# A change to a kernel

A Trainium2 kernel in raw Bass. Each change is traced through the code before it is run; then its result is given, and at the end why.

## The inputs

From the reference program:

~~~python
D_MODEL = 1024
BATCH = 1
SEQ = 256
DEPTH = 2
EPS = 1e-5
HEAD_DIM = 64
SSD_HEADS = 8
SSD_WIDTH = SSD_HEADS * HEAD_DIM
SSD_GROUPS = 2
SSD_STATE = 128
SSD_CHUNK = 128
CONV_K = 4
XBC_WIDTH = SSD_WIDTH + 2 * SSD_GROUPS * SSD_STATE
MOBA_HEADS = 4
MOBA_WIDTH = MOBA_HEADS * HEAD_DIM
MOBA_BLOCK = 256
MOBA_TOPK = 3
MOBA_QBLOCK = 64
SWA_HEADS = 4
SWA_KV_HEADS = 2
SWA_WIDTH = SWA_HEADS * HEAD_DIM
SWA_KV_WIDTH = SWA_KV_HEADS * HEAD_DIM
SWA_WINDOW = 128
SWA_BLOCK = 128
MIX_WIDTH = SSD_WIDTH + MOBA_WIDTH + SWA_WIDTH
N_IN = SSD_WIDTH + XBC_WIDTH + SSD_HEADS + 3 * MOBA_WIDTH + SWA_WIDTH + 2 * SWA_KV_WIDTH
PEER_HEADS = 8
PEER_TOPK = 16
PEER_NKEYS = 128
PEER_EXPERTS = PEER_NKEYS * PEER_NKEYS
PEER_DKEY = 256
PEER_HALF = PEER_DKEY // 2
PEER_CHUNK = 128
NSA_HEADS = 8
NSA_HEAD_DIM = 64
NSA_KV_HEADS = 2
NSA_GROUP = NSA_HEADS // NSA_KV_HEADS
NSA_WIDTH = NSA_HEADS * NSA_HEAD_DIM
KV_WIDTH = NSA_KV_HEADS * NSA_HEAD_DIM
CMP_LEN = 32
CMP_STRIDE = 16
def setup_inputs(seed=0):
    out = dict(first_inputs(seed))
    for name, value in second_inputs(seed + 1).items():
        if name != "x":
            out[name + "_2"] = value
    return out
def setup_inputs(seed=0):
    import zlib
    import numpy as np
    out = dict(_drawn_inputs(seed))
    spreads = {}
    factors = {'norm2_g': 2.884,
     'conv_b': 4.935,
     'ssd_norm_g': 3.953,
     'moba_norm_g': 4.514,
     'swa_sinks': 3.444,
     'swa_norm_g': 4.372,
     'ffn1_pre_g_2': 2.911,
     'ffn1_post_g_2': 3.714,
     'nsa_out_g_2': 3.427,
     'ret_gn_g_2': 6.096,
     'mix_post_g_2': 3.098,
     'xa_pre_g_2': 3.483,
     'xa_post_g_2': 3.343,
     'ffn2_pre_g_2': 5.3,
     'ffn2_post_g_2': 7.359}
    for name, (base, spread) in spreads.items():
        noise = np.random.default_rng([zlib.crc32(name.encode()), seed]).standard_normal(out[name].shape)
        drawn = base * np.exp(spread * noise) if base else spread * noise
        out[name] = __import__('jax').numpy.asarray(drawn.astype(out[name].dtype))
    for name, factor in factors.items():
        out[name] = (out[name] * factor).astype(out[name].dtype)
    return out
~~~

## The kernel

This version passes the check below. Parts that the changes do not touch are left out, as marked.

~~~python
from contextlib import ExitStack
import concourse.bass as bass
import numpy as np
from concourse import mybir
F32 = mybir.dt.float32
F32R = mybir.dt.float32r
BF16 = mybir.dt.bfloat16
U32 = mybir.dt.uint32
ALU = mybir.AluOpType
ACT = mybir.ActivationFunctionType
AX = mybir.AxisListType
P = 128
DEPTH = 2
D = 1024
T = 256
TT = T // P
KC = D // P
NBLK = 512
TILE = KC * NBLK
RING = 4
ADA_DVE = 6
PART = TILE // 2
# ... lines 23 to 28 left out
PH, PK, NKEYS = 8, 16, 128
PROWS = 3
PCOLS = PROWS * PK + 4 * (PK - PROWS)
TURNS = NKEYS // 4
GROUPS = T // 8
CHOOSE = 10
LEAD = 2 * CHOOSE + 1
# ... lines 36 to 45 stand in the diff
FC = D_FF // P
NSA_H, NSA_G = 8, 2
NCMP = (T - 32) // 16 + 1
JP = 16
NORMS_1 = (2 * DEPTH - 1) * TT
RH = 4
XH = 4
C_ID, C_STRICT, C_KEEP, C_CAUS, C_BAND, C_IOTA, C_END = np.cumsum([0, 128, 128, 384, 256, 384, 128]).tolist()
# ... lines 54 to 63 left out
        self.tile_base = tiles_before
# ... lines 65 to 69 left out
        self.tiles = {}
        self.parts = {}
        self.last_part = {}
    def fill(self, name, n, bank=None, times=1, parts=0, of=None, last=None, start=0):
# ... lines 74 to 91 left out
def plan_first(before=None):
# ... lines 93 to 106 left out
    def late(*tiles):
        for j in tiles if not before else ():
            p.fill("late", 1, start=j)
# ... lines 110 to 130 left out
    p.fill("sO", 1)
# ... lines 132 to 141 stand in the diff
    p.fill("U", 1, bank=0, times=TURNS, parts=1)
    p.fill("U", 1, bank=1, times=TURNS, parts=1, start=1)
    if before:
        p.fill("Ux0", 1, bank=1, times=TURNS - AHEAD, parts=1)
    for n, (layer, t, u) in enumerate(expert_order()):
        if before and layer == 0 and u == 1 and t >= AHEAD:
            p.fill("Ux1", 1, bank=3 - t, parts=1, start=t)
# ... lines 149 to 158 stand in the diff
    p.fill_base = [c + b for c, b in zip(before.fill_count, before.fill_base)]
# ... lines 160 to 216 left out
class At:
    def __init__(self, plan, l, banks_filled, banks_emptied, tiles_landed, tiles_used, ps, ring, part):
        self.plan, self.l, self.part = plan, l, part
        self.bf, self.be, self.tl, self.tu = banks_filled, banks_emptied, tiles_landed, tiles_used
        self.ps, self.ring = ps, ring
    def bank(self, name, i=0):
        return self.ps[:, self.plan.fills[name, i][0], :]
# ... lines 224 to 229 left out
    def filled(self, name, i=0, it=0):
# ... lines 231 to 233 left out
        return self.bf[b], self.l * self.plan.fill_count[b] + it + (self.plan.fill_base[b] + n + 1)
    def emptied(self, name, i=0, it=0):
        b, n = self._use(name, i, it)
        return self.be[b], n + 2
    def fill_sem(self, name, i=0):
# ... lines 239 to 261 stand in the diff
    def __init__(self, turn, n, sems):
# ... lines 263 to 269 left out
    def upper_free(self):
        return self.sems["upper_used"], self._count(0)
# ... lines 272 to 275 left out
    def lower_free(self):
        return self.sems["parts_done"], self._count(0)
    def lower(self):
        return self.sems["lower_ready"], self._count(RAW)
    def done(self):
        return self.sems["parts_done"], self._count(SPLIT)
# ... lines 282 to 287 left out
def two_mixers_and_peer_then_nsa_retention_memory(nc, a, out, gates_dram, mem_dram, ada_dram):
    firsts = [plan_first()]
# ... lines 290 to 292 left out
    with ctx:
        def sb(name, n, dt=F32):
            return ctx.enter_context(nc.sbuf_tensor(name, [P, n], dt))
        def sem(name):
            return ctx.enter_context(nc.semaphore(name))
        ring_at = -(-nc.sbuf_base // 32) * 32
        ring = ctx.enter_context(nc.sbuf_tensor("weights", [P, RING, TILE], F32))
        work_at = -(-nc.sbuf_base // 32) * 32
        work = sb("work", 16384)
        scr_at = -(-nc.sbuf_base // 32) * 32
        scr = sb("scr", 6144)
        mod_at = -(-nc.sbuf_base // 32) * 32
        mod = sb("mod", 6 * D)
# ... lines 306 to 311 left out
        cst = sb("cst", C_END)
# ... lines 313 to 322 left out
        upper_ready, upper_used = sem("upper_ready"), sem("upper_used")
        lower_ready, parts_done = sem("lower_ready"), sem("parts_done")
# ... lines 325 to 332 left out
        def S(name):
            if name not in signals:
                signals[name] = sem(name)
            return signals[name]
        def expert_part(l, it, n):
            return Part(it + (firsts[l].turn_base + firsts[l].turns - TURNS), n, piece_sems)
        def part(plan, l, name, i, after=0):
            return Part(l * plan.turns + plan.turn_base, plan.parts[name, i] + after, piece_sems)
# ... lines 341 to 348 left out
        zeros = caus[:, P:2 * P]
        iota = cst[:, C_IOTA:C_IOTA + P]
        def view(buf, at_, n, pat=None, **kw):
            v = buf[:, at_:at_ + n]
            return v.rearrange(pat, **kw) if pat else v
# ... lines 354 to 365 left out
        xs = view(scr, 0, 1024, "p (a n) -> p a n", a=TT)
        xdt = view(scr, 1024, 1024, "p (a n) -> p a n", a=TT)
        Aseg = view(scr, 2048, 768, "p (b n) -> p b n", b=2)
        tmpA = view(work, 0, 1024, "p (b n) -> p b n", b=2)
        tmpX = view(scr, 2048, 2048, "p (a n) -> p a n", a=TT)
# ... lines 371 to 382 stand in the diff
        cand = view(work, 8192, 16 * PCOLS, "p (g n) -> p g n", g=16)
# ... lines 384 to 386 left out
        V16 = view(scr, 0, 512, "p (g k) -> p g k", g=32)
# ... lines 388 to 411 left out
        lower = parts_at("weights_lower", [P, 2, PART], ring_at + 4 * 3 * TILE)
# ... lines 413 to 417 left out
        hid_up = parts_at("hidden_upper", [P, 2, 2, T], h_at)
        hid_lo = parts_at("hidden_lower", [P, 2, 2, T], h_at + 4 * 4 * T)
# ... lines 420 to 466 left out
        EPS1_COL, EPS2_COL = st[:, 320:321], st[:, 321:322]
# ... lines 468 to 475 left out
        def _(sp):
# ... lines 477 to 479 left out
            def load_raw(plan, l, src):
                for (name, i), n in plan.parts.items():
                    e = part(plan, l, name, i)
# ... lines 483 to 485 left out
            k = at(firsts[0], 0)
# ... lines 487 to 493 stand in the diff
            def load_late(s):
                if s >= LATE_BUFS:
                    sp.wait_ge(S("late_used"), s - LATE_BUFS + 1)
                sp.dma_start(late_sub(s), a["ada_l"][s]).then_inc(late_landed[s % LATE_BUFS], 16)
# ... lines 498 to 502 left out
            sp.sem_inc(S("held"), 1)
            for l in range(DEPTH):
# ... lines 505 to 531 left out
                        sp.dma_start(ada_bias_row[0:1, :], a["ada_b"][1:2, tile * NBLK:(tile + 1) * NBLK])\
# ... lines 533 to 536 left out
                def keep_row(tile):
                    sp.wait_ge(*k.emptied("row", tile))
# ... lines 539 to 541 left out
                for n, (layer, t, u) in enumerate(expert_order()):
                    e = expert_part(l, 0, n)
# ... lines 544 to 550 stand in the diff
                            if ada_sub_step(s) + 4 == n:
# ... lines 552 to 565 left out
            sp.wait_ge(S("col_in"), 16 * (1 + DEPTH))
            sp.wait_ge(S("rows_in"), 32 * (DEPTH + 1))
            sp.wait_ge(S("second_done"), DEPTH + 1)
# ... lines 569 to 571 left out
        def _(g):
            for b in range(8):
                g.sem_inc(banks_emptied[b], 1)
            for s in range(RING):
                g.sem_inc(tiles_used[s], 1)
            g.sem_inc(S("first_done"), 1)
            g.sem_inc(S("second_done"), 1)
            g.sem_inc(lower_ready, RAW)
            g.sem_inc(upper_used, SPLIT)
# ... lines 581 to 587 stand in the diff
                g.wait_ge(*part(firsts[l], 0, "wq", 7).lower())
# ... lines 589 to 595 left out
        def _(pe):
# ... lines 597 to 606 left out
                    pe.sem_inc(S("held"), 1)
# ... lines 608 to 616 left out
            def scaled_transposes(k, name, value, busy=0, src=x, signal="diag"):
                if busy:
                    keep_busy(k, name, busy)
                for t in range(TT):
                    pe.wait_ge(S(signal), value + (t + 1))
                    pe.sem_inc(S("held"), 1)
                    for i in range(4):
                        if t == 0:
                            pe.wait_ge(*k.free(name, i))
                        for e in range(2):
                            c = 2 * i + e
                            m = mm(k.bank(name, i)[:, (2 * e + t) * P:(2 * e + t + 1) * P],
                                   src[:, t, c * P:(c + 1) * P], diag[:, t, :], start=True, stop=True,
                                   skip_group_check=True)
# ... lines 631 to 706 left out
                pe.sem_inc(S("held"), 1)
# ... lines 708 to 794 left out
            for l in range(DEPTH):
                k = at(firsts[l], 0)
                def late_sum(*tiles):
                    for j in tiles if l == 0 else ():
                        s = KC * j + KC
                        pe.wait_ge(S("late_used"), s)
                        pe.wait_ge(*k.free("late", j))
                        mm(k.bank("late", j), ones, late_acc[j], start=True, stop=True)\
                            .then_inc(k.fill_sem("late", j), 1)
# ... lines 804 to 812 left out
                        pe.sem_inc(S("held"), 1)
# ... lines 814 to 891 left out
                for i in range(ATT_H):
                    pe.wait_ge(*k.emptied("sPT", i))
# ... lines 894 to 897 left out
                m.then_inc(k.fill_sem("sO"), 1)
# ... lines 899 to 905 left out
                pe.drain().then_inc(k.fill_sem("y", 0), 1)
                pe.drain().then_inc(k.fill_sem("y", 1), 1)
                for i in range(4):
# ... lines 909 to 914 stand in the diff
                    parts_by_feature(k, 0, "wq", i, src=hT1, fresh=(k, "h2T", "upper1", l * 12 + 8))
                for i in range(8):
                    pe.wait_ge(*k.emptied("wq", i))
                for i in range(8):
                    t, hp = i // 4, i % 4
                    pe.wait_ge(*k.free("s", i))
                    for j in range(4):
                        c = 4 * hp + j
                        key = colp[:, K1["k1" if j % 2 == 0 else "k2"]:][:, 0:P]
# ... lines 924 to 930 stand in the diff
                        by_feature(expert_part(l, 0, n), k.bank("U", u), hT1)
# ... lines 932 to 935 left out
                def ada_rows(n):
                    for tile in range(ADA_TILES if l + 1 < DEPTH else 0):
                        if ada_sub_step(KC * tile + KC - 1) + 2 == n:
                            pe.wait_ge(*k.free("row", tile))
                            pe.wait_ge(S("ada_used"), KC * tile + KC)
                            mm(k.bank("row", tile)[0:1, :], ones[:, 0:1], ada_acc[tile % 2], start=True, stop=True,
                               skip_group_check=True).then_inc(k.fill_sem("row", tile), 1)
# ... lines 943 to 946 left out
                for i in range(2):
# ... lines 948 to 951 left out
                    m.then_inc(k.fill_sem("eT", i), 1)
                def gate_group(i):
                    pe.wait_ge(S("hot"), l * GROUPS + (i + 1))
                    for j in range(2):
# ... lines 956 to 959 left out
                        m.then_inc(k.fill_sem("G", j), 1)
# ... lines 961 to 965 left out
# ... lines 966 to 971 stand in the diff
                    def one_pass(src, w):
                        for c in range(2):
                            for t_ in range(TT):
                                for dh in range(2):
                                    m = mm(k.bank("acc", 2 * t_ + dh), src[:, u, c, t_ * P:(t_ + 1) * P],
                                           w[:, c, dh * NBLK:(dh + 1) * NBLK], start=False, stop=False,
                                           skip_group_check=True)
# ... lines 979 to 984 stand in the diff
                    one_pass(hid_up, lo).then_inc(parts_done, 1)
                for n in range(2 * AHEAD, EXPERTS):
# ... lines 987 to 995 stand in the diff
# ... lines 996 to 998 left out
                    for nb in range(2):
                        parts_by_token(k, l, f + "d", 6 * nb, 2 * nb, tiles=6, chunks=FC, src=hid2,
# ... lines 1001 to 1072 left out
                pe.sem_inc(S("held"), 1)
# ... lines 1074 to 1135 left out
                pe.sem_inc(S("held"), 1)
                for i in range(4):
                    pe.wait_ge(*k.emptied("xv", i))
                pe.sem_inc(S("held"), 1)
# ... lines 1140 to 1142 left out
                    pe.sem_inc(S("held"), 1)
# ... lines 1144 to 1156 left out
                for i in range(XH):
                    pe.wait_ge(*k.emptied("xPT", i))
                    pe.wait_ge(*k.free("xO", i))
                    for e in range(2):
                        for c in range(2):
                            v0 = i * 2 * P + e * P
                            m = mm(k.bank("xO", i)[:, e * T:(e + 1) * T], vx[:, c, v0:v0 + P],
                                   PTx[:, i, c * T:(c + 1) * T], start=(c == 0), stop=(c == 1),
                                   skip_group_check=True)
# ... lines 1166 to 1170 left out
        def _(act):
# ... lines 1172 to 1175 left out
            def square_sum(src, junk, col):
                f(junk, src, ACT.Square, scale=float(D) ** -0.5, accum_out=SS[:, col:col + 1])\
                    .then_inc(S("square"), 1)
            def sqrt_table():
                f(stat(322, 1), EPS1_COL, ACT.Sqrt)
            def deviation(n, src, bias, scale=1.0):
                act.drain()
                f(RR[:, n:n + 1], SS[:, src:src + 1], ACT.Sqrt, bias=bias, scale=scale).then_inc(S("deviation"), 1)
# ... lines 1184 to 1199 left out
            def parts_ahead(plan, l, name, first_, n):
                for i in range(first_, first_ + n):
                    if plan.parts[name, i] + SPLIT < len(plan.parts):
                        upper_part(part(plan, l, name, i, after=SPLIT))
            def upper_tokens(k, name, signal, banks=range(4), to=hT_up):
                for i in banks:
                    act.wait_ge(*k.filled(name, i))
                    f(to[:, 2 * i:2 * i + 2, :].rearrange("p c t -> p (c t)"), k.bank(name, i), ACT.Copy)\
# ... lines 1208 to 1214 stand in the diff
            f(cT, craw, ACT.Silu).then_inc(S("cond"), 1)
# ... lines 1216 to 1234 left out
            for l in range(DEPTH):
# ... lines 1236 to 1246 left out
                def late_take(*tiles):
                    for j in tiles if l == 0 else ():
                        c = ADA_BACK[j]
                        take(k, "late", j, mod[:, c * NBLK:(c + 1) * NBLK])
# ... lines 1251 to 1254 left out
                def ahead(name, first_, n=1):
                    parts_ahead(firsts[l], 0, name, first_, n)
# ... lines 1257 to 1314 left out
                upper_tokens(k, "yT", "upper1", (2, 3))
# ... lines 1316 to 1322 stand in the diff
                    deviation(t, t, EPS1_COL)
# ... lines 1324 to 1327 left out
                for n in range(SPLIT):
# ... lines 1329 to 1335 stand in the diff
                        act.wait_ge(S("gated"), l * (2 * TURNS) + (2 * (t - AHEAD) + 2))
# ... lines 1337 to 1358 left out
                    act.sem_inc(S("held"), 1)
# ... lines 1360 to 1400 left out
                if l + 1 < DEPTH:
                    for t in range(TT):
                        act.wait_ge(S("x_peer"), l * TT + (t + 1))
                        square_sum(x[:, t, :], tmpX[:, t, :], t)
                        deviation(t, t, EPS1_COL)
                    act.wait_ge(S("first_done"), l + 2)
# ... lines 1407 to 1427 stand in the diff
                k = at(second, l)
                def upper_gains(name, g0):
                    for i in range(4):
                        act.wait_ge(*k.filled(name, i))
                        act.sem_inc(S("held"), 1)
                        for c in (2 * i, 2 * i + 1):
                            m = f(hT2[0][:, c, :], k.bank(name, i)[:, (c % 2) * T:(c % 2 + 1) * T], ACT.Copy,
                                  scale=colp[:, g0 + c:g0 + c + 1])
# ... lines 1436 to 1445 stand in the diff
                        act.sem_inc(S("held"), 1)
                        m = f(dst[:, 2 * i + e, :], k.bank(name, 2 * i + e)[:, 0:T], ACT.Copy, **kw)
                    m.then_inc(S(signal), 1)
                def after(n, name, i, factor):
                    if i == 2:
                        act.wait_ge(S("first_half"), (l * 4 + (n + 1)) * TT)
                        act.sem_inc(S("held"), 1)
# ... lines 1453 to 1455 left out
                        act.wait_ge(*k.filled(name, i))
# ... lines 1457 to 1464 stand in the diff
                act.sem_inc(S("held"), 1)
                def ffn(name, n):
                    upper_gains(name + "T", K2[name])
                    if name == "f1":
                        upper_part(part(second, l, "f1gu", 1))
                    else:
                        for i in range(4):
                            act.wait_ge(*k.emptied("f2T", i))
# ... lines 1473 to 1475 left out
                    for i in range(0, FC, 2):
                        j = i // 2
                        past = n // 3 * (FC // 2) + j
                        def first_halves(dst, part_):
                            for e in range(2):
                                act.wait_ge(*k.filled(name + "gu", 2 * part_ + e))
                                act.sem_inc(S("held"), 1)
# ... lines 1483 to 1490 left out
                        act.sem_inc(S("held"), 1)
# ... lines 1492 to 1499 left out
                        after(n, name + "d", i, 0.5)
# ... lines 1501 to 1507 stand in the diff
# ... lines 1508 to 1514 left out
                for t in range(TT):
                    act.wait_ge(*k.filled("nsv", t))
                    act.sem_inc(S("held"), 1)
# ... lines 1518 to 1554 left out
                for i in range(4):
# ... lines 1556 to 1562 stand in the diff
                    take(k, "xv", i, vx[:, i % 2, (i // 2) * NBLK:(i // 2 + 1) * NBLK])
# ... lines 1564 to 1583 left out
                for i in range(2, 4):
# ... lines 1585 to 1594 stand in the diff
                for j, (src, junk) in enumerate(parts):
# ... lines 1596 to 1607 left out
            def masked_max(k, name, i, bias, dst, heads, top):
                v.wait_ge(*k.filled(name, i))
                v.sem_inc(S("held"), 1)
# ... lines 1611 to 1617 left out
            def lower_part(p_):
                s = p_.r % SPLIT
                v.wait_ge(*p_.upper())
                v.wait_ge(*p_.lower_free())
                v.tensor_tensor(lower[:, s, :], raw[:, p_.r, :], upper[:, s, :].bitcast(F32), ALU.subtract)\
                    .then_inc(lower_ready, 1)
# ... lines 1624 to 1627 left out
            def lower_tokens(k, name, lower_, signal, before, banks=range(4), upper_=hT_up):
                for n, i in enumerate(banks):
                    v.wait_ge(S(signal), before + (n + 1))
# ... lines 1631 to 1639 left out
            for l in range(DEPTH):
# ... lines 1641 to 1643 left out
                def modulated(half):
                    c = slice(half * NBLK, (half + 1) * NBLK)
                    gain = mod[:, D:2 * D][:, c]
                    if half == 0:
# ... lines 1648 to 1654 stand in the diff
                                           op0=ALU.add, op1=ALU.mult)
                    v.drain()
                    for t in range(TT):
# ... lines 1658 to 1661 left out
                        m.then_inc(S("h1" if half else "h1_half"), 1)
                for i, c_ in enumerate(ADA_FRONT if l == 0 else ()):
# ... lines 1664 to 1667 left out
                    acc = mod[:, c_ * NBLK:(c_ + 1) * NBLK]
# ... lines 1669 to 1674 left out
                def scaled_and_shifted(gain, shift, value, signal):
                    for t in range(TT):
                        v.tensor_tensor(h[:, t, :], x[:, t, :], gain, ALU.mult)
                    for t in range(TT):
                        v.wait_ge(S("deviation"), value + (t + 1))
# ... lines 1680 to 1683 left out
                if l == 0:
# ... lines 1685 to 1688 left out
                    v.wait_ge(*k.slot_over(3))
# ... lines 1690 to 1695 stand in the diff
                def late_pieces(first_, n):
                    for s in range(first_, first_ + n if l == 0 else first_):
                        tile, i = divmod(s, KC)
                        acc = late_acc[tile]
                        v.wait_ge(late_landed[s % LATE_BUFS], 16 * (s // LATE_BUFS) + 16)
                        v.drain()
                        v.scalar_tensor_tensor(out=acc, in0=late_sub(s), scalar=cT[:, i:i + 1], in1=acc,
                                               op0=ALU.mult, op1=ALU.add).then_inc(S("late_used"), 1)
                if l == 0:
                    lower_tokens(k, "hT", hT1[1], "upper1", 2, (2, 3))
                    lower_part(part(firsts[0], 0, "xbc", 1))
                    v.wait_ge(S("late_bias_in"), 16 * len(ADA_BACK))
# ... lines 1708 to 1782 left out
                def decayed(i):
                    v.wait_ge(*k.emptied("seg", i))
                    v.tensor_tensor(Ldec[:, i, :], Ldec[:, i, :], cbm[:, i // 4, :], ALU.mult).then_inc(S("m_ssd"), 1)
                seg_in(0)
                seg_in(1)
# ... lines 1788 to 1793 stand in the diff
                for i in range(ATT_H):
                    masked_max(k, "mS", i, caus, mP[:, i, :], ATT_H, 176)
                v.drain()
# ... lines 1797 to 1802 stand in the diff
                    v.tensor_tensor(xdt[:, t, :].rearrange("p (h d) -> p h d", d=HD),
# ... lines 1804 to 1823 left out
# ... lines 1824 to 1829 stand in the diff
                ahead("z", 1)
# ... lines 1831 to 1847 left out
                parts = [(t, c0, 256, g0) for c0, g0 in ((512, R1["moba"]), (768, R1["swa"])) for t in range(TT)]
# ... lines 1849 to 1860 left out
                for t in range(TT):
                    v.wait_ge(*k.emptied("z", t))
# ... lines 1863 to 1867 left out
                for t in range(TT):
                    v.scalar_tensor_tensor(out=h[:, t, 0:SSD_W], in0=h[:, t, 0:SSD_W], scalar=RS[:, t:t + 1],
# ... lines 1870 to 1877 stand in the diff
                v.scalar_tensor_tensor(out=gain2, in0=gain2, scalar=1.0, in1=rowp[:, R1["n2"]:R1["n2"] + D],
                                       op0=ALU.add, op1=ALU.mult)
                for nb in range(2):
                    c = slice(nb * NBLK, (nb + 1) * NBLK)
                    for t in range(TT):
                        if nb == 1 and t == 0:
                            v.wait_ge(S("early1"), l + 1)
                        else:
                            v.wait_ge(*k.filled("wout", 2 * nb + t))
                        v.tensor_tensor(tmpA[:, t, :], k.bank("wout", 2 * nb + t), mod[:, 2 * D:3 * D][:, c], ALU.mult)\
                            .then_inc(k.empty_sem("wout", 2 * nb + t), 1)
                        v.drain()
                        m = v.tensor_tensor(x[:, t, c], x[:, t, c], tmpA[:, t, :], ALU.add)
# ... lines 1891 to 1905 stand in the diff
                    v.wait_ge(*k.emptied("s", i))
                v.sem_inc(S("held"), 1)
# ... lines 1908 to 1924 left out
                for a0, a1, n, at_ in ((0, PROWS, PK, 0), (PROWS, PK, 4, PROWS * PK)):
                    shape = [P, 16, a1 - a0, n]
                    v.tensor_tensor(cand[:, :, at_:at_ + (a1 - a0) * n].rearrange("p g (a b) -> p g a b", b=n),
# ... lines 1928 to 1931 left out
# ... lines 1932 to 1938 stand in the diff
                    v.tensor_single_scalar(Cd[:, j, :], Cu.rearrange("p g k -> p (g k)"), n, op)
# ... lines 1940 to 1994 left out
                def ada_piece(s):
                    tile, i = divmod(s, KC)
                    acc = ada_acc[tile % 2]
# ... lines 1998 to 2001 left out
                        v.sem_inc(S("held"), 1)
# ... lines 2003 to 2018 left out
                v.wait_ge(*expert_part(l, 0, LEAD + SPLIT - 1).lower())
                for n, (layer, t, u) in enumerate(expert_order()):
                    if n < LEAD:
                        continue
                    if layer == 1 and t + 1 < TURNS:
                        v.wait_ge(*expert_part(l, 0, n).done())
# ... lines 2025 to 2031 stand in the diff
# ... lines 2032 to 2035 left out
                    if l + 1 < DEPTH:
# ... lines 2037 to 2041 left out
                        if n == 122:
                            v.wait_ge(S("mod_in"), 32)
                            v.wait_ge(S("par1_in"), 64)
                            v.sem_inc(S("held"), 1)
# ... lines 2046 to 2056 left out
                        v.tensor_tensor(tmpX[:, t, nb * NBLK:(nb + 1) * NBLK], k.bank("acc", i),
                                        mod[:, 5 * D + nb * NBLK:5 * D + (nb + 1) * NBLK], ALU.mult)\
                            .then_inc(k.empty_sem("acc", i), 1)
                    v.drain()
                    v.tensor_tensor(x[:, t, :], x[:, t, :], tmpX[:, t, :], ALU.add).then_inc(S("x_peer"), 1)
# ... lines 2062 to 2071 left out
                def ahead(name, first_, n=1):
                    parts_ahead(second, l, name, first_, n)
# ... lines 2074 to 2086 left out
                        v.sem_inc(S("held"), 1)
# ... lines 2088 to 2115 left out
                    v.sem_inc(S("held"), 1)
# ... lines 2117 to 2123 left out
                        v.sem_inc(S("held"), 1)
# ... lines 2125 to 2144 left out
                                v.sem_inc(S("held"), 1)
# ... lines 2146 to 2157 left out
                        v.sem_inc(S("held"), 1)
# ... lines 2159 to 2169 left out
                        v.sem_inc(S("held"), 1)
# ... lines 2171 to 2400 left out
    q, key = i[:, None], i[None, :]
# ... lines 2402 to 2446 left out
        z, xbc, dt, mq, mk, mv, sq, sk, sv = np.split(w, np.cumsum([512, 1024, 8, 256, 256, 256, 256, 128]), 1)
# ... lines 2448 to 2494 left out
~~~

## The check

Each version is built for the chip and then run in the instruction-level simulator with its race detector on. The run must end, and the outputs must be finite and agree with the reference within bounds. A version can fail by a data race, a semaphore race, a deadlock, NaN or inf, wrong values, a read of memory that it has not written, or a refusal by the build. The simulator fills memory that was never written with NaN and refuses most reads of bytes that still belong to an earlier tile. The race detector takes semaphore waits and drains, with what follows from them, as order. Queue order serves between TensorE's matmuls and transposes, except in the row-tile case below; on another engine it does not order a compute instruction's write after an earlier compute instruction's read, whatever the distance. It also counts as data races, when nothing orders them, two engines on one PSUM bank and 32-partition quadrant, reads included; two matmuls from different row tiles of one tiling mode into one bank and quadrant; and two Pool instructions in which different Q7 cores both read or both write the same 16 partitions, the cores being counted from each operand's start partition. A wait on an engine's compute instruction covers its earlier compute instructions. Most reads of SBUF or PSUM bytes last written under another tensor's name are refused, padding included.

## Change 1, to the kernel above

~~~diff
--- before.py
+++ after.py
@@ -36,10 +36,11 @@
 AHEAD = CHOOSE + GROUPS // 4 + 2
 ADA_TILES = 6 * D // NBLK
 ADA_SUBS = KC * ADA_TILES
-ADA_FRONT = (6, 7, 8, 9, 2, 0, 3, 1)
-ADA_BACK = (4, 5, 10, 11)
+ADA_FRONT = (8, 9, 2, 0, 3, 1)
+ADA_BACK = (4, 5, 6, 7, 10, 11)
 ADA_LATE = KC * len(ADA_BACK)
-LATE_BUFS = 4
+LATE_BUFS = 7
+FIRST_SLOT = 2
 EXPERTS = 4 * TURNS
 EPS1, EPS2 = 1e-5, 1e-6
 D_FF = 2816
@@ -132,10 +133,11 @@
     p.fill("y", 2)
     p.fill("yT", 4)
     p.fill("wout", 4, last=(2, 2, 3, 3))
+    late(2, 3)
     p.fill("h2T", 4)
     p.fill("wq", 8, parts=1)
     p.fill("s", 8)
-    late(2, 3)
+    late(4, 5)
     p.fill("eT", 2, bank=4)
     p.fill("G", 2, bank=6, times=GROUPS)
     p.fill("acc", 4, bank=4)
@@ -149,10 +151,9 @@
         for tile in range(0 if before else ADA_TILES):
             if ada_sub_step(KC * tile + KC - 1) + 2 == n:
                 p.fill("row", 1, bank=3 - tile, start=tile)
-    p.per_slot = len(p.tiles) // RING
     p.turns = len(p.parts) // 4 + TURNS
     p.turn_base = before.turn_base + before.turns if before else 0
-    assert len(p.tiles) % RING == 0 and len(p.parts) % 4 == 0
+    assert len(p.parts) % 4 == 0
     return p
 def plan_second(before):
     p = Plan([c + b for c, b in zip(before.count, before.bank_base)], 0)
@@ -239,23 +240,24 @@
         return self.bf[self.plan.fills[name, i][0]]
     def empty_sem(self, name, i=0):
         return self.be[self.plan.fills[name, i][0]]
-    def _tile(self, name, i, it):
+    def _tile(self, name, i):
         n = self.plan.tiles[name, i]
-        return n % RING, self.l * self.plan.per_slot + it + (self.plan.tile_base + n // RING)
+        return (n + FIRST_SLOT) % RING, n // RING
     def tile(self, name, i):
-        return self.ring[:, self.plan.tiles[name, i] % RING, :]
+        return self.ring[:, self._tile(name, i)[0], :]
     def landed(self, name, i):
-        s, n = self._tile(name, i, 0)
+        s, n = self._tile(name, i)
         return self.tl[s], 16 * n + 16
     def slot_free(self, name, i):
-        s, n = self._tile(name, i, 0)
+        s, n = self._tile(name, i)
         return self.tu[s], n + 1
     def used_sem(self, name, i):
-        return self.tu[self.plan.tiles[name, i] % RING]
+        return self.tu[self._tile(name, i)[0]]
     def land_sem(self, name, i):
-        return self.tl[self.plan.tiles[name, i] % RING]
+        return self.tl[self._tile(name, i)[0]]
     def slot_over(self, slot):
-        return self.tu[slot], self.l * self.plan.per_slot + (self.plan.tile_base + self.plan.per_slot + 1)
+        tiles = [key for key in self.plan.tiles if self._tile(*key)[0] == slot]
+        return self.tu[slot], len(tiles) + 1
 RAW = 4
 SPLIT = 2
 class Part:
@@ -371,12 +373,13 @@
         final_g = view(scr, 4864, D)
         hT_all = hT[:, :, :].rearrange("p c t -> p (c t)")
         def ada_bias(c):
-            b, at_ = (scr, 0) if c < 4 else (hT_all, 6)
+            b, at_ = (scr, 0) if c < 4 else (hT_all, 8)
             return b[0:1, (c - at_) * NBLK:(c - at_ + 1) * NBLK]
-        late_acc = [view(scr, 2816 + NBLK * j, NBLK) for j in range(4)]
+        late_acc = [view(mod, NBLK * c, NBLK) for c in ADA_BACK]
         def late_sub(s):
             j = s % LATE_BUFS
-            return view(*(((scr, 4864), (scr, 5376), (work, 14888), (work, 15400))[j]), NBLK)
+            return view(*(((scr, 3328), (scr, 3840), (scr, 4352), (scr, 4864), (scr, 5376), (work, 14888),
+                           (work, 15400))[j]), NBLK)
         qT = view(work, 0, 4096, "p (c t) -> p c t", c=16)
         sc = view(work, 8192, 4096, "p (g n) -> p g n", g=32)
         sc2 = view(work, 12288, 4096, "p (g n) -> p g n", g=32)
@@ -487,7 +490,8 @@
             for (name, i), n in firsts[0].tiles.items():
                 sp.sem_inc(S("held"), 1)
                 load(k, name, i, a["ada_w"][n])
-            late_loads = {2: (0, 4), 3: (4, 8), 4: (8, 12), 5: (12, 16), 18: (16, 20), 20: (20, 24), 23: (24, 28)}
+            late_loads = {2: (0, 4), 3: (4, 7), 5: (7, 11), 6: (11, 15), 7: (15, 19), 8: (19, 23), 13: (23, 26),
+                          14: (26, 29), 15: (29, 32), 18: (32, 37), 19: (37, 39), 21: (39, 43), 23: (43, 47)}
             def late_bias_in(tile):
                 c = ADA_BACK[tile] * NBLK
                 sp.dma_start(late_acc[tile][0:1, :], a["ada_b"][0:1, c:c + NBLK]).then_inc(S("late_bias_in"), 16)
@@ -544,7 +548,7 @@
                     sp.wait_ge(*e.raw_free())
                     sp.dma_start(raw[:, e.r, :], a["experts"][l, n]).then_inc(raw_landed[e.r], 16)
                     if l == 0 and n == 1:
-                        for s in range(28, ADA_LATE):
+                        for s in range(47, ADA_LATE):
                             load_late(s)
                     if l + 1 < DEPTH:
                         for s in range(ADA_SUBS):
@@ -581,7 +585,7 @@
             g.sem_inc(parts_done, SPLIT)
             for b in range(2):
                 g.sem_inc(gates_spilled[b], 16)
-            for j in range(4):
+            for j in range(len(ADA_BACK)):
                 g.memset(late_acc[j], 0.0)
             g.drain().then_inc(S("late_zero"), 1)
             for l in range(DEPTH):
@@ -909,6 +913,8 @@
                     if i % 2 == 0:
                         signal, banks = ("att_out", (2, 3)) if i == 0 else ("ssd_out", (0, 1))
                         transposes(k, "yT", h, signal, l * TT, banks=banks)
+                    if i == 3:
+                        late_sum(2, 3)
                     half_by_token(k, 0, "wout", i, src=hT1, fresh=(k, "yT", "upper1", l * 12 + 4, True))
                 transposes(k, "h2T", h, "h2", l * TT, busy=2)
                 for i in range(8):
@@ -924,7 +930,7 @@
                         m = mm(k.bank("s", i)[:, j * P:(j + 1) * P], qT[:, c, t * P:(t + 1) * P], key,
                                start=True, stop=True, skip_group_check=True)
                     m.then_inc(k.fill_sem("s", i), 1)
-                late_sum(2, 3)
+                late_sum(4, 5)
                 def first_layer(n, t, u):
                     pe.wait_ge(*k.free("U", u, t))
                     if t < AHEAD or l == 0:
@@ -966,6 +972,21 @@
                 for i in range(4):
                     pe.wait_ge(*k.free("acc", i))
                     mm(k.bank("acc", i), zeros, cst[:, 0:NBLK], start=True, stop=False, skip_group_check=True)
+                def last_piece(up, lo):
+                    for t_ in range(TT):
+                        for src, w in ((hid_lo, up), (hid_up, up), (hid_up, lo)):
+                            for c in range(2):
+                                for dh in range(2):
+                                    m = mm(k.bank("acc", 2 * t_ + dh), src[:, 1, c, t_ * P:(t_ + 1) * P],
+                                           w[:, c, dh * NBLK:(dh + 1) * NBLK], start=False, stop=False,
+                                           skip_group_check=True)
+                            if t_ == TT - 1 and src is hid_up and w is up:
+                                m.then_inc(upper_used, 1)
+                        if t_ == TT - 1:
+                            m.then_inc(parts_done, 1)
+                        for dh in range(2):
+                            mm(k.bank("acc", 2 * t_ + dh)[:, 0:2], zeros, cst[:, 0:2], start=False, stop=True,
+                               skip_group_check=True).then_inc(k.fill_sem("acc", 2 * t_ + dh), 1)
                 def second_layer(n, t, u):
                     p_ = expert_part(l, 0, n)
                     up, lo = halves_of(p_, 2)
@@ -979,6 +1000,11 @@
                         return m
                     pe.wait_ge(*p_.upper())
                     pe.wait_ge(S("gated"), l * (2 * TURNS) + t * 2 + (u + 1))
+                    if n == EXPERTS - 1:
+                        pe.wait_ge(*p_.lower())
+                        pe.sem_inc(S("held"), 1)
+                        last_piece(up, lo)
+                        return
                     one_pass(hid_lo, up)
                     one_pass(hid_up, up).then_inc(upper_used, 1)
                     pe.wait_ge(*p_.lower())
@@ -987,9 +1013,6 @@
                     layer, t, u = order[n]
                     (first_layer, second_layer)[layer](n, t, u)
                     ada_rows(n)
-                for i in range(4):
-                    mm(k.bank("acc", i)[:, 0:2], zeros, cst[:, 0:2], start=False, stop=True,
-                       skip_group_check=True).then_inc(k.fill_sem("acc", i), 1)
             with pe.Fori(0, DEPTH) as l:
                 k = at(second, l)
                 def ffn(f, n):
@@ -1208,7 +1231,7 @@
                         .then_inc(S(signal), 1)
             act.dma_start(craw, a["c"]).then_inc(S("c_in"), 16)
             act.dma_start(scr[0:1, 0:4 * NBLK], a["ada_b"][0:1, 0:4 * NBLK]).then_inc(S("mod_bias"), 16)
-            act.dma_start(hT_all[0:1, :], a["ada_b"][0:1, 6 * NBLK:10 * NBLK]).then_inc(S("mod_bias"), 16)
+            act.dma_start(hT_all[0:1, 0:2 * NBLK], a["ada_b"][0:1, 8 * NBLK:10 * NBLK]).then_inc(S("mod_bias"), 16)
             act.dma_start(cst[:, :], a["const1"]).then_inc(S("const_in"), 16)
             act.dma_start(x[:, :, :], a["x"][0].rearrange("(a p) n -> p a n", a=TT)).then_inc(S("x_in"), 16)
             act.wait_ge(S("c_in"), 16)
@@ -1316,7 +1339,9 @@
                 root("one", 2 * l + 2)
                 ahead("wout", 0)
                 upper_tokens(k, "yT", "upper1", (0, 1))
-                ahead("wout", 1, 3)
+                ahead("wout", 1, 2)
+                late_take(2, 3)
+                ahead("wout", 3)
                 for t in range(TT):
                     act.wait_ge(S("x_mixed"), l * TT + (t + 1))
                     square_sum(x[:, t, :], tmpX[:, 0, :], t)
@@ -1329,7 +1354,7 @@
                     upper_part(expert_part(l, 0, n))
                 for i in range(1, 8, 2):
                     take(k, "s", i, sc[:, 4 * i:4 * i + 4, :])
-                late_take(2, 3)
+                late_take(4, 5)
                 def gelu(n, t, u):
                     act.wait_ge(*expert_part(l, 0, n).done())
                     if t >= AHEAD:
@@ -1407,21 +1432,28 @@
                     mod_back(5, 6)
             act.wait_ge(S("fin_in"), 16)
             act.wait_ge(S("col_in"), 16)
+            act.wait_ge(S("gated"), DEPTH * 2 * TURNS)
             def rows(l, name, n, signal):
                 act.dma_start(mod[:, R2[name]:R2[name] + n],
                               a["row2"][bass.ds(l, 1), R2[name]:R2[name] + n].broadcast_to([P, n]))\
                     .then_inc(S(signal), 16)
-            for t in range(TT):
-                act.wait_ge(S("x_peer"), (DEPTH - 1) * TT + (t + 1))
-                square_sum(x[:, t, :], h[:, t, :], t)
-                deviation(t, t, EPS1_COL)
-            act.wait_ge(S("first_done"), DEPTH + 1)
             rows(0, "f1", 3 * D, "rows_in")
             rows(0, "nsa", D, "rows_in")
             act.dma_start(memnT.rearrange("p c t -> p (c t)"), mem_dram).then_inc(S("mem_back"), 16)
             act.dma_start(rowp[:, 0:3072], a["const2"][:, 0:3072]).then_inc(S("const2_in"), 16)
             act.dma_start(work[:, 14832:14832 + 1536], a["const2"][:, C2["ret"]:C2["end"]])\
                 .then_inc(S("const2_in"), 16)
+            def before(l, n, t):
+                act.wait_ge(S("x_new"), (l * 4 + n) * TT + (t + 1))
+                square_sum(x[:, t, :], h[:, t, :], 4 + t)
+                deviation(2 + t, 4 + t, EPS2_COL)
+            for t in range(TT):
+                act.wait_ge(S("x_peer"), (DEPTH - 1) * TT + (t + 1))
+                square_sum(x[:, t, :], tmpX[:, t, :], t)
+                deviation(t, t, EPS1_COL)
+            for t in range(TT):
+                before(0, 0, t)
+            act.wait_ge(S("first_done"), DEPTH + 1)
             act.dma_start(mod[:, R2["end"]:R2["end"] + 484], a["const2"][:, C2["cbias"]:C2["ret"]])\
                 .then_inc(S("const2_in"), 16)
             with act.Fori(0, DEPTH) as l:
@@ -1436,10 +1468,6 @@
                         m.then_inc(S("upper_gain"), 1)
                 def ahead(name, first_, n=1):
                     parts_ahead(second, l, name, first_, n)
-                def before(n, t):
-                    act.wait_ge(S("x_new"), (l * 4 + n) * TT + (t + 1))
-                    square_sum(x[:, t, :], h[:, t, :], 4 + t)
-                    deviation(2 + t, 4 + t, EPS2_COL)
                 def first_halves_of(name, dst, i, signal, **kw):
                     for e in range(2):
                         act.wait_ge(*k.filled(name, 2 * i + e))
@@ -1457,8 +1485,6 @@
                     square_sum(k.bank(name, i), h[:, i % 2, (i // 2) * NBLK:(i // 2 + 1) * NBLK], i)
                     if i >= 2:
                         deviation(i - 2, i, SS[:, 4 + i:5 + i], scale=factor ** -2)
-                for t in range(TT):
-                    before(0, t)
                 upper_part(part(second, l, "f1gu", 0))
                 rows(l, "f2", D, "row_f2_in")
                 act.wait_ge(S("col_in"), l * 16 + 16)
@@ -1501,7 +1527,7 @@
                     ahead(name + "d", 11)
                 ffn("f1", 0)
                 for t in range(TT):
-                    before(1, t)
+                    before(l, 1, t)
                 upper_gains("nT", K2["mix"])
                 for i in range(2):
                     ahead("nin", i)
@@ -1556,7 +1582,7 @@
                     ahead("xk", i)
                     first_halves_of("xk", kx, i, "xk_first")
                     if i < TT:
-                        before(2, i)
+                        before(l, 2, i)
                 for i in range(4):
                     if i % 2 == 0:
                         ahead("xv", i, 2)
@@ -1585,10 +1611,12 @@
                     after(2, "xo", i, 1.0)
                 ahead("xo", 3)
                 for t in range(TT):
-                    before(3, t)
+                    before(l, 3, t)
                 rows(l + 1, "f1", 3 * D, "rows_in")
                 rows(l + 1, "nsa", D, "rows_in")
                 ffn("f2", 3)
+                for t in range(TT):
+                    before(l + 1, 0, t)
         @block.vector
         def _(v):
             def mean_squares(parts, n):
@@ -1648,7 +1676,7 @@
                         v.wait_ge(S("n1_in"), 16)
                         v.wait_ge(S("front_deviation"), TT)
                         v.reciprocal(RS[:, 0:TT], RR[:, 0:TT])
-                    for i in range(2 * half + 4, 2 * half + 6):
+                    for i in range(2 * half + 2, 2 * half + 4):
                         v.wait_ge(*k.emptied("ada", i))
                     v.sem_inc(S("held"), 1)
                     v.scalar_tensor_tensor(out=gain, in0=gain, scalar=1.0, in1=rowp[:, R1["n1"]:R1["n1"] + D][:, c],
@@ -1690,6 +1718,7 @@
                     lower_part(part(firsts[0], 0, "xbc", 0))
                 else:
                     scaled_and_shifted(mod[:, D:2 * D], mod[:, 0:D], TT, "h1")
+                    lower_part(part(firsts[l], 0, "xbc", 1))
                     v.memset(xpad[:, :, 0:3], 0.0).then_inc(S("xpad0"), 1)
                 def ahead(name, first_, n=1):
                     parts_ahead(firsts[l], 0, name, first_, n)
@@ -1788,6 +1817,7 @@
                 ahead("mq", 0, 2)
                 seg_in(2)
                 seg_in(3)
+                late_pieces(16, 3)
                 ahead("sq", 0)
                 if l == 0:
                     v.wait_ge(S("mem_kept"), 16)
@@ -1797,6 +1827,7 @@
                 v.tensor_scalar(stat(184, 8), stat(176, 8), -1.0, None, ALU.mult).then_inc(S("mmax"), 1)
                 seg_in(4)
                 seg_in(5)
+                late_pieces(19, 3)
                 ahead("sq", 1)
                 for t in range(TT):
                     v.wait_ge(*k.filled("xs", t))
@@ -1824,6 +1855,7 @@
                 v.drain()
                 for i in range(4):
                     decayed(i)
+                late_pieces(22, 3)
                 ahead("z", 0)
                 for i in (4, 5):
                     decayed(i)
@@ -1870,8 +1902,10 @@
                                            in1=rowp[:, R1["ssd"]:R1["ssd"] + SSD_W], op0=ALU.mult, op1=ALU.mult)\
                         .then_inc(S("ssd_out"), 1)
                 ahead("wout", 0)
+                late_pieces(25, 5)
                 lower_tokens(k, "yT", hT1[1], "upper1", l * 12 + 6, (0, 1))
                 ahead("wout", 1)
+                late_pieces(30, 2)
                 for j in range(2 if l == 0 else 0):
                     v.wait_ge(*k.emptied("late", j))
                 gain2 = mod[:, 4 * D:5 * D]
@@ -1891,15 +1925,17 @@
                         if nb == 1:
                             m.then_inc(S("x_mixed"), 1)
                     v.drain()
+                for j in range(2, 4 if l == 0 else 2):
+                    v.wait_ge(*k.emptied("late", j))
                 scaled_and_shifted(gain2, mod[:, 3 * D:4 * D], 2 * l * TT, "h2")
                 ahead("wout", 2)
                 lower_tokens(k, "h2T", hT1[1], "upper1", l * 12 + 8)
                 ahead("wout", 3)
-                late_pieces(16, 4)
+                late_pieces(32, 4)
                 for i in range(0, 8, 2):
                     ahead("wq", i, 2)
                     take(k, "wq", i, qT[:, 2 * i:2 * i + 2, :])
-                    late_pieces(20 + 2 * i, 4 if i < 6 else 0)
+                    late_pieces(36 + 2 * i, 4 if i < 6 else 0)
                 for i in range(0, 8, 2):
                     take(k, "s", i, sc[:, 4 * i:4 * i + 4, :])
                 for i in range(8):
@@ -1932,7 +1968,7 @@
                 best_16(16, cand, sc_c, Vc, Cu)
                 v.tensor_tensor(gate, Vc[:, :, :], Vc[:, :, 0:1].broadcast_to([P, 16, PK]), ALU.subtract)\
                     .then_inc(S("gmax"), 1)
-                for j in range(2, 4 if l == 0 else 2):
+                for j in range(4, 6 if l == 0 else 4):
                     v.wait_ge(*k.emptied("late", j))
                 for j, (op, n) in enumerate(((ALU.logical_shift_right, 4), (ALU.bitwise_and, 15),
                                              (ALU.logical_shift_right, 2), (ALU.bitwise_and, 3))):
@@ -2025,7 +2061,7 @@
                         gate_hidden(t + 1, u)
                     if n + SPLIT < EXPERTS:
                         lower_part(expert_part(l, 0, n + SPLIT))
-                    elif l + 1 < DEPTH:
+                    elif l + 1 < DEPTH and n + 1 < EXPERTS:
                         lower_part(part(firsts[l + 1], 0, "xbc", n + SPLIT - EXPERTS))
                     if l and layer == 0 and t >= AHEAD:
                         halves_added(t, u)
~~~

### Trace

1. Hunks in order.
- Constants: `ADA_FRONT` 8→6 tiles, `ADA_BACK` 4→6, `ADA_LATE` 32→48, `LATE_BUFS` 4→7, `FIRST_SLOT = 2`.
- Plan: `late(2, 3)` after "wout", `late(4, 5)` after "s"; `per_slot` and its assertion go.
- `At`: ring slot `(n + 2) % 4`, count `n // 4`; `slot_over` counts tiles.
- Views: `ada_bias`, `late_acc` (now in `mod`), `late_sub` (7 buffers).
- SP: `late_loads` table, tail from 47.
- Pool: 6 memsets.
- PE: `late_sum(2, 3)` at wout i=3, `late_sum(4, 5)`, `last_piece`.
- ACT: bias DMA, late takes, `before` hoisted, rows moved ahead of statistics.
- DVE: "ada" indices, `lower_part` moved to the next layer's start, `late_pieces` spread, emptied waits.

2. Ring slots. Only layer 0 has ada tiles in the printed SP loop (`for (name, i), n in firsts[0].tiles.items()`). With 6 tiles, n=0..5 take slots 2, 3, 0, 1, 2, 3. Counts are n//4: 0,0,0,0,1,1. Slot 2: the first tile needs `slot_free` value 1, which Pool's initial `tiles_used` increment gives; n=4 needs 2. `slot_over(3)` counts n=1 and n=5, so 3: initial 1 plus two uses. `slot_over(0)` gives 2. Each agrees. The lower halves sit at `ring_at + 4 * 3 * TILE`, slot 3, and `v.wait_ge(*k.slot_over(3))` precedes the first. The last tile, 5, is in slot 3, so this wait covers the whole front. Other overlays use slots 0 to 2 in unprinted lines; each `slot_over` is now exact per slot. Does the dropped `it`/`l` matter? Only if second plans hold tiles; `plan_second` builds `Plan(..., 0)` and the asserted tile counts are otherwise unprinted.

3. Weight order. SP loads `a["ada_w"][n]`, so the host must order tiles by `ADA_FRONT`; `ada_l[s]` by `ADA_BACK`. The host packing is in the left-out lines and may use the constants; the printed lines do not decide it.

4. Bias. `ada_bias(c)`: c=8 gives `hT_all[0:1, 0:512]`, c=9 gives 512:1024. ACT's DMA brings `8*NBLK:10*NBLK` into `0:2*NBLK`. c=0..3 come from scr 0:2048. Both DMAs still add 16 each to `mod_bias`, so 32 stays. Matches.

5. `late_acc` locations. `ADA_BACK` = 4,5,6,7,10,11 lie in `mod` at 2048, 2560, 3072, 3584, 5120, 5632. The chunks 8,9,2,0,3,1 are the front. They are disjoint. Pool memsets them, then SP's bias DMA fills row 0; `late_zero` is what SP presumably waits on, unchanged. Does anything else write those chunks before? `late_take(j)` copies the bank into `mod[:, c*NBLK:(c+1)*NBLK]` with c=`ADA_BACK[j]`, the accumulator itself. PE reads it as rhs in `mm(k.bank("late", j), ones, late_acc[j])`; the take waits on filled, so the read is over. Are mod and late_acc the same tensor name? `view(mod, ...)` keeps the name.

6. Front "ada" indices. `modulated`: for half 0 now waits `emptied("ada", 2..3)`, half 1 `4..5`. Front tile positions: 2 is c=2, 3 is c=0, 4 is c=3, 5 is c=1. Half 0 needs gain c=2 and shift c=0; half 1 needs 3 and 1. Right. The `acc` loop on DVE uses `ADA_FRONT` generically.

7. `late_sub` buffers: scr 3328, 3840, 4352, 4864, 5376 (ending 5888), work 14888 and 15400 (ending 15912). Old: scr 4864, 5376, and accumulators 2816..4864. New scr use is 3328..5888, inside old 2816..5888. But the live range differs: old accumulators lived from the start to `late_sum(2, 3)` after "s". So scr 2816..4864 was reserved through that time, and 4864..5888 until the last piece. `tmpX` is scr 2048..4096 and ACT writes `square_sum(x[:, t, :], tmpX[:, 0, :], t)` after `x_mixed`: tmpX[:,0,:] is 2048..3072. That is below 3328. `Aseg` ends at 2816. DVE `tmpX[:, t, ...]` with t=1 comes after layer 1 experts, later than all loads. `V16` is 0..512. The top-16 uses of scr in unprinted lines were outside 3840..4864 until the old tiles ended.

8. When does the last use end? Old: `late_pieces(20 + 2 * i, 4 if i < 6 else 0)` for i=0,2,4 covers 20..32. New: 16..18, 19..21, 22..24, 25..29, 30..31, 32..35, then 36+2i for i=0,2,4: 36..39, 40..43, 44..47. Sum: 48 contiguous, with 0..15 by earlier left-out calls (unchanged, 16 pieces as before). Accumulation is complete for 32..47 by the same point as before. Scr lifetime ends at the same point.

9. `late_landed[s % LATE_BUFS]` needs seven semaphores. The line creating them is left out; presumably `range(LATE_BUFS)`. Load gating: `s >= 7` waits `late_used >= s - 6`, meaning piece s-7 consumed. In-order use means it holds.

10. Deadlock of loads. `late_loads` keys are steps of SP's loop: 2→0..4, 3→4..7, 5→7..11, 6→11..15, 7→15..19, 8→19..23, 13→23..26, 14→26..29, 15→29..32, 18→32..37, 19→37..39, 21→39..43, 23→43..47; tail 47. Contiguous. The keys index raw part loads in an unprinted loop. Does SP block on piece s-7 while DVE needs a raw part SP has not issued? Load 22 waits piece 15, consumed by the earlier pieces; load 23 (at 13) waits piece 16, which is after `seg_in(3)`; load 25 waits 18. At 14, load 28 waits 21 (after `seg_in(5)`); at 15, load 31 waits 24, before `ahead("z", 0)`. DVE's `late_pieces(16, 3)` follows `ahead("mq", 0, 2)`.

11. Parts in order of the first plan: the fill lines 110 to 130 are left out, and RAW=4 raw buffers give a lookahead. With parts xbc 4, mq 2, sq 2, z 2, wout 4, wq 8 plus others summing to a multiple of four, raw n is freed on part n-4. At wait 24 at key 15, DVE has run to before `ahead("z", 0)`, which prepares a part SPLIT=2 beyond z 0. If wout 0 is after z 1, that part is wout 0. From the end: `late_loads` at 18 waits on 30−..: load 36 waits 29, which is after `ahead("wout", 0)` preparing wout 2. Load 38 at 19 waits 31, after `ahead("wout", 1)` preparing wout 3. Load 42 at 21 waits 35, after `ahead("wout", 3)` preparing wq 1. Load 46 at 23 waits 39, after `ahead("wq", 0, 2)` preparing wq 2, 3.

12. Number the parts. Old keys 18, 20, 23 held loads 16..28: load 27 waited on 23 (i=0: 20..23), the same `ahead("wq",0,2)` point, at key 23. So at 23, point wq 0 is proven live. Old 20 held load 23 waiting on 19 (`late_pieces(16, 4)` after `ahead("wout", 3)`), so 20 is live with that point; new 21 uses it later, so is live? A later key only means more parts are issued before the block. Old 18 held load 19, waiting 15, no help. If wq 3 is needed at 23, wout 3 prepared at 19: consistent spacing with wout 0 = part 12 or so: `ahead("wout",3)` prepares wq 1 at old key 20. Let wq 1 index w+1 be issued before the block at 20, so w+1 ≤ 20; likewise wq 3, w+3 ≤ 23 → w ≤ 20. So w ≤ 19 or so, wout 3 = w−1 ≤ 18 and wout 2 ≤ 17. Then key 18 needs wout 2 issued (≤17), yes. Key 19 needs wout 3 ≤18, yes. Key 15, point before `ahead("z", 0)`, needs everything through z 1: w−5 ≤ 14, yes. Key 14 needs `ahead("sq", 0)` preparing at most two beyond sq 0, key 13 `ahead("mq", 0, 2)`. With order mq, sq, z: sq 1 = at most 12, z 0 ≤ 13, prepared before key 14. These fit.

13. PE `late_sum(2, 3)`: waits `late_used >= 8*3+8 = 32` for j=3. Pieces 24..31 end at `late_pieces(30, 2)` before DVE's `wout` loop, and after `lower_tokens(... (0, 1))`. PE at wout i=3 has wout 0..2 matmuls queued; DVE reaches piece 31 without waiting on wout fills beyond those. But `half_by_token(... i=2)` and the transposes precede. `lower_tokens` (0,1) needs transposes at i=2: issued earlier. `ahead("wout", 1)` needs upper of wout 3, from ACT `ahead("wout", 1, 2)`, and lower_free on wout 1's use: PE i=1. Closes.

14. ACT `late_take(2, 3)` then `ahead("wout", 3)`: PE i=3 does `late_sum` first, needing no ACT item after the take. DVE's `ahead("wout", 1)` uses wout 3's upper, made by ACT `ahead("wout", 1)`. Closes. Bank use: `fill("late")` of 2, 3 now comes between "wout" and "h2T"; issue order late before last wout fill. Banks come from automatic allocation. If late 2 or 3 takes a bank that wout 2 or 3 uses before it, `free` would wait for a wout emptied: PE at i=3 waiting for wout fills it has yet to issue would hang. `half_by_token` i is a half part; `early1` and `last` suggest banks 2,3 finish at i=3. Allocation is in left-out lines; with "wout" four banks live, another four are available. Old h2T took four banks after wout, and yT's four banks (emptied by DVE before) are older. Late 2, 3 get the oldest, likely yT's first two, emptied.

15. DVE reads `mod` 3D:5D after `late_take(2,3)`. `gain2` is chunks 8,9, front. Shift `mod[:, 3D:4D]` is 6, 7: `ADA_BACK` positions 2, 3, and `emptied("late", 2..3)` is waited on. `2D:3D` is 4, 5, late 0, 1, waited. 5D is 10, 11, late 4, 5, waited before the experts.

16. `last_piece`: PE per t_ does all three passes then closes the two banks. `upper_used` is incremented at t_=1 after (hid_up, up): earlier uses finished in order. `parts_done` follows on the t_=1 last matmul. `m` there is (hid_up, lo), not the same instruction as the upper one. Fill of acc in order 0,1,2,3. Row/bank groups unchanged.

17. Lower part moved. Old: at n=EXPERTS-1 DVE made `xbc 1` lower; now at l=1 start after `scaled_and_shifted(... "h1")`. `n + 1 < EXPERTS` leaves n=126 with xbc 0. Lower order by count is kept. PE needs it only for xbc after h1. For l=1 n=126/127 nothing either way; the second plan's first lowers are in unprinted lines.

18. ACT reorder. `rows(0, "f1", ...)` overwrites `mod[:, R2[..]]` before the old `first_done` wait. DVE still reads `mod[:, 5*D ...]` in the acc step of the last layer. R2's f1 span 3D and nsa D: if inside 0:4D they miss 5D (5120..6144). The only deferred DMA, `mod[:, R2["end"]...]`, stays after `first_done`, consistent with its landing in the 5D region. The new `gated` wait, value 2*2*32=128, is DVE's last gate, past layer-1 uses of gains, shifts, `rowp` and `work` top-k data. Does `gated` order all DVE reads of work 14832..16368 and rowp? DVE's earlier reads precede its gated increment; a wait on an engine's compute instruction covers its earlier compute instructions. PE and `halves_added` stay in question: work there holds late buffers and gate data. DVE `halves_added(t, u)` acts only in layer 0 trips, before the last gates. `mem_back` writes memnT, location unseen; `mem_dram` was kept earlier.

19. Junk: `square_sum(x, tmpX[:, t, :], t)` in place of `h`. DVE wrote tmpX[:, t, :], read it in the add that increments `x_peer`; ACT waits for that. `before(0, 0, t)` writes `h` after `x_new`, made by DVE after the peer deviation; `h`'s other readers ended. `before(l + 1, 0, t)` at the loop's end waits `x_new` (l*4+4)*2+t+1: for the last l this is value 17, 18 with DEPTH=2. DVE must raise it after the last ffn. Old waits reached l*4+3 → 16 in the loop; the final norm may be needing x_new's last count. The old loop's `before(0, t)` at l=1 used 4*2, so DVE raises x_new after each ffn2; x must also be final for the output. If DVE's final update in `Fori` is uniform, it increments for l=1 too.

20. Deviation at last trip adds two increments to `deviation`, not consumed unless the final norm waits for them. `final_g`, scr 4864, and the final stage read `mean_squares` or deviation in the left-out lines. The extra square writes SS 4..5, and its deviation RR 2..3, which nothing printed reads at the end; `h` is junk. `EPS2` matches rms.

21. Weighing: the riskiest new accesses are ACT's early `rows` into `mod`, held by the `gated` wait with the 5D chunk kept out, and the late loads, held by the `late_used` wait. No fault followed from a printed line; the residual doubt is unprinted bank allocation and part indices. The forecast is a pass.

Verdict before the run: it passes the check (chance of passing: 66 in 100).

### Result

The version passed the check. It also gave the right result on a Trainium2 chip.

## Why change 1 passed

A near version failed with a data race:

~~~text
RaceCondition: Single-core race (core 0)
WRITE(h) without proper synchronization with prior op READ(hidden_upper_54) which is PE instruction #11763, but this WRITE is only synchronized with PE instructions through #11753.
Prior Instruction I-15615 :  PE Matmult out=[dt.float32@ps_set+3584:[[4096, 128], [1, 512]]] in=[dt.float32r@weights_lower_52_set+2560:[[4096, 128], [1, 512]], dt.float32r@hidden_upper_54_set+640:[[1024, 128], [1, 128]]] start_tensor_calc=False stop_tensor_calc=False tile_size=(128, 128) tile_position=(0, 0) 
[cut]
~~~

From that version to this one:

~~~diff
--- before.py
+++ after.py
@@ -1450,5 +1450,5 @@
             for t in range(TT):
                 act.wait_ge(S("x_peer"), (DEPTH - 1) * TT + (t + 1))
-                square_sum(x[:, t, :], h[:, t, :], t)
+                square_sum(x[:, t, :], tmpX[:, t, :], t)
                 deviation(t, t, EPS1_COL)
             for t in range(TT):
~~~

The easiest place to break is ACT's sum of squares after the last expert. `hid_up` and `hid_lo` are placed from `h_at`, so a write to `h` overwrites operands PE may still read; the message confirms that `h` and `hidden_upper` share bytes.

The change makes `last_piece` finish acc 0 and 1 (`t_` 0) before the `t_` 1 matmuls. DVE can therefore raise the first `x_peer` while PE still reads `hid_up`. The near version then wrote `h[:, t, :]`. Its message fits: the write is synchronized only through #11753, and the tenth matmul of `t_` 1, after 4 + 4, is c = 0, dh = 1 of the `(hid_up, lo)` pass. That matches #11763, with offset 640 = 512 + 128 in `hid_up`, 2560 = 2048 + 512 in `lower`, and PSUM 3584 = bank 7, acc 3. #11753 is thus likely the closing matmul of acc 1.

Here the line is `square_sum(x[:, t, :], tmpX[:, t, :], t)`. DVE's last read of that `tmpX` half precedes its `x_peer` increment, on which ACT waits. The later `before(0, 0, t)` does write `h`, but follows ACT's wait for `x_peer` of t = 1, which needs acc 2 and 3, closed after every hidden read. The check's rule decides: waits and drains are the order it counts between engines.

The trace in hindsight. The forecast was right, but the trace closed the deciding point only in part. Step 19 rightly shows the `tmpX` write ordered by `x_peer`. It then says "`h`'s other readers ended" without naming PE's reads of `hid_up` and `hid_lo` or the `x_peer` wait of t = 1 that ends them. Step 16 saw the new order of `last_piece` and not that acc 0 and 1 finish while hidden reads remain. Step 21 ranked other accesses riskier.

Step 7 is false in part: the old accumulators 0 and 1 (scr 2816 to 3840) did not live until `late_sum(2, 3)`. DVE waits for `emptied("late", j)` of j = 0 and 1 before `gain2`, and ACT's `tmpX[:, 0, :]` write after `x_mixed` (scr 2048 to 3072) overlaps the first of them. The last sentence of step 8 therefore fails for scr 3328 to 3840, which now serves as a load buffer as late as piece 42; the pass shows that nothing clashed there. Steps 3, 9, 12, 14, 18 and 20 rest on left-out lines or a guess: host packing, the semaphore list, part indices, bank choice, the `R2` layout, the final norm. Step 19 also guesses DVE's last `x_new`. The pass settles these for the simulator, and the chip gave the right result.

To carry over. When a change makes accumulators signal completion one token tile at a time, check each scratch output written after the first signal against tensors at the same address that the remaining matmuls still read.
